# A change to a kernel

A Trainium2 kernel in raw Bass. Each change is traced through the code before it is run; then its result is given, and at the end why.

## The inputs

From the reference program:

~~~python
D_MODEL = 2048
BATCH = 1
SEQ = 512
DEPTH = 1
N_META = 16
W_A = D_MODEL
H_A = 16
HD_A = W_A // H_A
CONV_A = 4
LRU_C = 8.0
W_B = D_MODEL
CONV_B = 31
EPS = 1e-6
SPLIT_SIZES = (W_A, W_A, W_B, W_B, W_B, D_MODEL, D_MODEL)
N_IN = sum(SPLIT_SIZES)
SPLIT_IDX = tuple(int(v) for v in np.cumsum(SPLIT_SIZES)[:-1])
kernel_name = "hybrid_rglru_conformer_conv_block"
_drawn_inputs = setup_inputs
def setup_inputs(seed: int = 0) -> dict:
    key = jax.random.key(seed)
    ks = jax.random.split(key, 24)
    f32 = jnp.float32
    nrm = lambda k, shape, s: (jax.random.normal(k, shape, f32) * s).astype(f32)
    x = jax.random.normal(ks[0], (BATCH, SEQ, D_MODEL), f32)
    meta = nrm(ks[1], (N_META, D_MODEL), 1.0)
    norm_g = 1.0 + nrm(ks[2], (DEPTH, D_MODEL), 0.05)
    w_in = nrm(ks[3], (DEPTH, D_MODEL, N_IN), D_MODEL ** -0.5)
    conv_a_w = nrm(ks[4], (DEPTH, CONV_A, W_A), CONV_A ** -0.5)
    conv_a_b = nrm(ks[5], (DEPTH, W_A), 0.02)
    w_rg = nrm(ks[6], (DEPTH, H_A, HD_A, HD_A), HD_A ** -0.5)
    b_rg = nrm(ks[7], (DEPTH, W_A), 0.02)
    w_ig = nrm(ks[8], (DEPTH, H_A, HD_A, HD_A), HD_A ** -0.5)
    b_ig = nrm(ks[9], (DEPTH, W_A), 0.02)
    a_c = jax.random.uniform(ks[10], (DEPTH, W_A), f32, 0.9, 0.999)
    s = a_c ** (1.0 / LRU_C)
    lru_lambda = jnp.log(s) - jnp.log1p(-s)
    conv_b_w = nrm(ks[11], (DEPTH, CONV_B, W_B), CONV_B ** -0.5)
    conv_b_b = nrm(ks[12], (DEPTH, W_B), 0.02)
    ln_b_g = 1.0 + nrm(ks[13], (DEPTH, W_B), 0.05)
    ln_b_b = nrm(ks[14], (DEPTH, W_B), 0.02)
    w_proj_a = nrm(ks[15], (DEPTH, W_A, D_MODEL), W_A ** -0.5)
    w_proj_b = nrm(ks[16], (DEPTH, W_B, D_MODEL), W_B ** -0.5)
    w_out = nrm(ks[17], (DEPTH, D_MODEL, D_MODEL), D_MODEL ** -0.5)
    final_g = 1.0 + nrm(ks[18], (D_MODEL,), 0.05)
    return {"x": x, "meta": meta, "norm_g": norm_g, "w_in": w_in,
            "conv_a_w": conv_a_w, "conv_a_b": conv_a_b, "w_rg": w_rg, "b_rg": b_rg,
            "w_ig": w_ig, "b_ig": b_ig, "lru_lambda": lru_lambda,
            "conv_b_w": conv_b_w, "conv_b_b": conv_b_b, "ln_b_g": ln_b_g, "ln_b_b": ln_b_b,
            "w_proj_a": w_proj_a, "w_proj_b": w_proj_b, "w_out": w_out, "final_g": final_g}
def setup_inputs(seed=0):
    import zlib
    import numpy as np
    out = dict(_drawn_inputs(seed))
    spreads = {}
    factors = {'norm_g': 2.763,
     'b_rg': 32.829,
     'b_ig': 26.697,
     'conv_b_b': 8.0,
     'ln_b_g': 4.932,
     'ln_b_b': 8.0}
    for name, (base, spread) in spreads.items():
        noise = np.random.default_rng([zlib.crc32(name.encode()), seed]).standard_normal(out[name].shape)
        drawn = base * np.exp(spread * noise) if base else spread * noise
        out[name] = __import__('jax').numpy.asarray(drawn.astype(out[name].dtype))
    for name, factor in factors.items():
        out[name] = (out[name] * factor).astype(out[name].dtype)
    return out
~~~

## The kernel

This version passes the check below. Parts that the changes do not touch are left out, as marked.

~~~python
from contextlib import ExitStack
import concourse.bass as bass
from concourse import mybir
ALU = mybir.AluOpType
ACT = mybir.ActivationFunctionType
F32 = mybir.dt.float32
F32R = mybir.dt.float32r
ds = bass.ds
P = 128
EPS = 1e-6
LRU_C = 8.0
BODY = 16
RING = 2
# ... lines 14 to 23 left out
class Steps:
    def __init__(self, engine, semaphore):
        self.engine, self.semaphore, self.base, self.n = engine, semaphore, 0, 0
# ... lines 27 to 32 left out
    def at(self, base):
        self.base, self.n = base, 0
    def total(self):
        assert isinstance(self.base, int)
        return self.base + self.n
def hybrid_trunk(nc, x, x_channels, meta_channels, parameters, w_in, w_rg, w_ig, w_proj_a, w_proj_b, w_out,
                 final_g, kernel_a, kernel_b, conv_spill, gated_a_spill, out):
    D = x.shape[2]
    SEQ = x.shape[1]
# ... lines 42 to 44 left out
    HS = SEQ // 2
    KH = D // P // 2
# ... lines 47 to 52 left out
    PAIRS = CT // 2
# ... lines 54 to 63 left out
    with ctx:
        def sb(name, shape, dt=F32):
            return ctx.enter_context(nc.sbuf_tensor(name, shape, dt))
        def sem(name):
            return ctx.enter_context(nc.semaphore(name))
        x_hi, x_lo = sb("x_hi", [P, CT, T], F32R), sb("x_lo", [P, CT, T], F32R)
        t_hi, t_lo = sb("t_hi", [P, 4, KH, HS], F32R), sb("t_lo", [P, 4, KH, HS], F32R)
        y_hi, y_lo = (t[:, :, :, :].rearrange("p b j n -> p (b j n)").rearrange("p (k s) -> p k s", k=CT)
                      for t in (t_hi, t_lo))
        raw = sb("raw", [P, RING, 1024])
        w_hi, w_lo = sb("w_hi", [P, RING, 1024], F32R), sb("w_lo", [P, RING, 1024], F32R)
        raw_v, w_hi_v, w_lo_v = (t[:, :, :].rearrange("p s (k n) -> p s k n", k=4) for t in (raw, w_hi, w_lo))
        def cut_slots(s):
# ... lines 77 to 79 left out
            return [x_part[:, r:r + 4, META + HS:].rearrange("p r (h n) -> p r h n", h=2) for x_part in (x_hi, x_lo)]
# ... lines 81 to 90 left out
        rec = xa_pad[:, :, 4:]
        conv_a = work(2, T)
        inp = work(2, T)
        decay = work(2, T)
        sig_gb = work(2, T)
        yb_pad = work(2, KB - 1 + T)
        conv_b = work(2, SEQ)
        wide = sb("wide", [P, D])
        gate_raw = wide[:, 0:512].rearrange("p (g h j) -> p g h j", g=2, h=2)
        silu_sa = wide[:, 512:512 + 2 * SEQ].rearrange("p (t s) -> p t s", t=2)
        pairs = wide[:, :].rearrange("p (s t n) -> p s t n", s=2, t=2)
        meta_x, meta_squares = (wide[:, n * CT * META:(n + 1) * CT * META].rearrange("p (j m) -> p j m", j=CT)
                                for n in range(2))
        squares = wide[:, 512:].rearrange("p (n s) -> p n s", n=3)
        params = sb("params", [P, CT, COLS])
        lru_cols, conv_cols = sb("lru_cols", [P, 2, COLS]), sb("conv_cols", [P, 2, COLS])
        total = sb("total", [P, SEQ])
        average = sb("average", [P, P])
        stats = sb("stats", [P, 72])
        sums_a, sums_b = wide[:, 3 * SEQ:], region[:, (CT - 1) * SEQ:]
        assert used[0] <= (CT - 1) * SEQ
        with ExitStack() as branch_only:
            gate_hi, gate_lo = (branch_only.enter_context(nc.sbuf_tensor(n, [P, 2, 2, P], F32R))
                                for n in ("gate_hi", "gate_lo"))
            c_hi, c_lo = (branch_only.enter_context(nc.sbuf_tensor(n, [P, HALF], F32R)) for n in ("c_hi", "c_lo"))
        aux = sb("aux", [P, 2 * HS + 2 * SEQ])
        u2, u3 = (aux[:, n * HS:(n + 1) * HS] for n in range(2))
# ... lines 118 to 125 stand in the diff
        params_loaded, meta_loaded = sem("params_loaded"), sem("meta_loaded")
        x_loaded = [sem(f"x_loaded{n}") for n in range(PAIRS)]
        x_reloaded = [sem(f"x_reloaded{t}") for t in range(TT)]
        average_ready, eps_ready = sem("average_ready"), sem("eps_ready")
        lambda_abs, lambda_exp = sem("lambda_abs"), sem("lambda_exp")
        meta_squared, meta_summed, meta_mean, meta_rms, meta_normed, meta_hi, meta_lo = (
            sem(f"meta_{n}") for n in ("squared", "summed", "mean", "rms", "normed", "hi", "lo"))
        raw_x_hi, raw_x_lo = sem("raw_x_hi"), sem("raw_x_lo")
        x_squared, x_summed, x_mean, x_rms = sem("x_squared"), sem("x_summed"), sem("x_mean"), sem("x_rms")
        x_normed, norm_hi, norm_lo, norm_lo_pool = sem("x_normed"), sem("norm_hi"), sem("norm_lo"), sem("norm_lo_pool")
        sa_scaled, decay_columns_ready = sem("sa_scaled"), sem("decay_columns_ready")
        raw_loaded = [sem(f"raw_loaded{s}") for s in range(RING)]
        hi_ready, lo_ready, multiplied = sem("hi_ready"), sem("lo_ready"), sem("multiplied")
        xa_copied, conv_a_done, c_hi_ready, c_lo_ready = (
            sem("xa_copied"), sem("conv_a_done"), sem("c_hi_ready"), sem("c_lo_ready"))
        gate_loaded, gate_hi_ready, gate_lo_ready = (
            sem("gate_loaded"), sem("gate_hi_ready"), sem("gate_lo_ready"))
        gates_multiplied, gates_read = sem("gates_multiplied"), sem("gates_read")
        sa_sigmoid, sa_silu, decay_ready, root_ready = (
            sem("sa_sigmoid"), sem("sa_silu"), sem("decay_ready"), sem("root_ready"))
        ya_ready, ya_spilled = sem("ya_ready"), sem("ya_spilled")
        ya_loaded = [sem(f"ya_loaded{n}") for n in range(4)]
        ya_hi, ya_lo = sem("ya_hi"), sem("ya_lo")
        t_summed, t_hi_ready, t_lo_ready = sem("t_summed"), sem("t_hi_ready"), sem("t_lo_ready")
        gb_sigmoid, vb_gated = sem("gb_sigmoid"), sem("vb_gated")
        conv_b_done, conv_b_spilled = sem("conv_b_done"), sem("conv_b_spilled")
        summed, mean_ready = sem("summed"), sem("mean_ready")
        total_cleared = sem("total_cleared")
        block_loaded = [sem(f"block_loaded{n}") for n in range(4)]
        s2_ready, s3_ready, s4_ready = (sem(f"s{n}_ready") for n in range(2, 5))
        s1_summed = [sem(f"s1_summed{n}") for n in range(2)]
        seeded, u2_ready, u3_ready = sem("seeded"), sem("u2_ready"), sem("u3_ready")
        c11_ready, c12_ready, c21_ready, c22_ready = (sem(f"c{n}_ready") for n in (11, 12, 21, 22))
        o_gated, o_spilled = sem("o_gated"), [sem(f"o_spilled{n}") for n in range(2)]
        sb_silu, yb_ready, yb_t_ready, yb_t_spilled = (
            sem("sb_silu"), sem("yb_ready"), sem("yb_t_ready"), sem("yb_t_spilled"))
        ln_loaded, ln_centred, ln_squared = sem("ln_loaded"), sem("ln_centred"), sem("ln_squared")
        centred_spilled, yb_n1_ready, yb_t2_ready = sem("centred_spilled"), sem("yb_n1_ready"), sem("yb_t2_ready")
        var_ready, std_ready, rstd_ready = sem("var_ready"), sem("std_ready"), sem("rstd_ready")
        ln_scaled, ln_silu = sem("ln_scaled"), sem("ln_silu")
        operand_loaded = [sem(f"operand_loaded{n}") for n in range(7)]
        operand_hi, operand_lo = sem("operand_hi"), sem("operand_lo")
        p_ready = sem("p_ready")
        merged_summed = [sem(f"merged_summed{s}") for s in range(2)]
        merged_loaded = [sem(f"merged_loaded{g}") for g in range(PAIRS)]
        merged_hi, merged_ready = sem("merged_hi"), sem("merged_ready")
        g_loaded = sem("g_loaded")
        last_multiplied, gained = sem("last_multiplied"), sem("gained")
        residual_added, out_squared, out_summed, out_rms, out_rstd = (
            sem("residual_added"), sem("out_squared"), sem("out_summed"), sem("out_rms"), sem("out_rstd"))
        out_ready, out_stored = [sem(f"out_ready{h}") for h in range(2)], sem("out_stored")
        act_done, dve_done = sem("act_done"), sem("dve_done")
        NORM_TILES = {5: range(0, 3), 6: range(3, 5), 8: range(5, 8), 9: range(8, 12), 10: range(12, CT)}
        LO_BY_DVE = 3
        STD = 3
        NX = 3 * PAIRS - STD
        NV = NX + PAIRS
        C0 = PAIRS * BODY
        W0 = C0 + 4 * STD
        A0 = W0 + 7 * NX
        B0 = A0 + 4 * PAIRS
        O0 = B0 + 7 * PAIRS
        MA, MB, SB, PA, PB = range(5)
        A11, S1, S2, A12, S3, A22, S4 = range(7)
        UNIT = (S1, S2, A12, S3, A11, A22, S4)
        LAST_UNITS = (NX - 1, NV - 1)
# ... lines 192 to 217 left out
        def winograd_operands(v):
            one, two = (blocks[:, 2 * (v % 2) + h] for h in range(2))
# ... lines 220 to 225 left out
        def token_operand(q):
            if q in (A11, A12, S4):
                k, t = (0 if q == A11 else KH), META + (HS if q == S4 else 0)
                return [part[:, k:k + KH, t:t + HS] for part in (x_hi, x_lo)]
# ... lines 230 to 243 left out
        yb_spill = nc.dram_tensor("yb_operand", (7, P, KH, HS), F32, kind="Internal").ap()
        m_spill = nc.dram_tensor("m_spill", (CT, P, SEQ), F32, kind="Internal").ap()
        OUT_STREAM = [divmod(n - n // 4, 8) if n % 4 < 3 else (LAST, n // 4) for n in range(2 * BODY)]
        assert LAST == 3
        block = ctx.enter_context(nc.Block())
        @block.sync
        def _(sp):
            def body(b, sources, x_too=False):
                for p, source in enumerate(sources):
                    if x_too and p < 4:
                        for n in (2 * p, 2 * p + 1):
                            sp.dma_start(channels[:, 2 * n:2 * n + 2, :], x_channels[:, 2 * n:2 * n + 2, :])\
                                .then_inc(x_loaded[n], 16)
                    wait(sp, lo_ready, plus(b * BODY, p + 1 - RING))
                    width = source.shape[2]
                    to = raw[:, p % RING, :].rearrange("p (k n) -> p k n", n=width)
                    sp.dma_start(to, source).then_inc(raw_loaded[p % RING], 16)
            def columns(view, start):
                return [view[:, 4 * q:4 * q + 4, ds(start, 256)] for q in range(4)]
            def branch_body(i, x_too=False):
                body(i, [c for col in (COL_XA, COL_SA, COL_GB, COL_VB)
                         for c in columns(w_in_v, plus(i * 256, col))], x_too)
            sp.dma_start(meta_x, meta_channels).then_inc(meta_loaded, 16)
            sp.dma_start(params[:, :, :], parameters).then_inc(params_loaded, 16)
            branch_body(0, x_too=True)
            with sp.Fori(1, PAIRS) as i:
                branch_body(i)
            def load_chunk(n, source):
                k = 2 * raw_count(n) - 2 + slot(n)
# ... lines 273 to 279 stand in the diff
                    sp.wait_ge(lo_ready, chunk(NV - 1, S3) + 1)
                else:
                    sp.wait_ge(lo_ready, n + 1 - RING)
                width = source.shape[2]
                sp.dma_start(raw[:, k % RING, :].rearrange("p (k n) -> p k n", n=width), source)\
                    .then_inc(raw_loaded[k % RING], 16)
            def load_blocks(v, h):
                if v < 2:
                    if v == 0:
                        sp.wait_ge(ya_ready, CT)
                    else:
                        sp.wait_ge(vb_gated, CT)
                        sp.wait_ge(conv_b_spilled, 16 * PAIRS)
                        sp.wait_ge(summed, CT)
# ... lines 294 to 299 stand in the diff
                sp.dma_start(blocks[:, b], w_source(w_of(v))[h]).then_inc(block_loaded[b], 16)
            def load_ya(n):
                q = (S1, S2, S3, A22)[n]
                if n == 0:
                    sp.wait_ge(ya_spilled, 16 * PAIRS)
                sp.wait_ge(multiplied, chunk(NX - 1, q) + 1)
                j = y_place(4 * n)
                sp.dma_start(y_lo[:, j:j + 4, :].bitcast(F32), gated_a_spill[4 * n:4 * n + 4].rearrange("t p s -> p t s"))\
                    .then_inc(ya_loaded[n], 16)
            def load_operand(q):
                if q in (A11, A12, S4):
                    sp.wait_ge(multiplied, A0)
                    for s in range(2):
                        sp.wait_ge(o_spilled[s], spills((SB + 1) * PAIRS + s))
                else:
                    sp.wait_ge(multiplied, B0 - 4 + (S1, S2, S3, A22).index(q) + 1)
                    sp.wait_ge(yb_t_spilled, 32 * PAIRS)
                sp.dma_start(token_operand(q)[1].bitcast(F32), yb_spill[spilled_block(q)])\
                    .then_inc(operand_loaded[q], 16)
            for n in range(C0, W0):
                load_chunk(n, w_in_v[:, 4 * (n % 4):4 * (n % 4) + 4, ds(COL_MA + 256 * ((n - C0) // 4), 256)])
                if n == C0 + 4:
                    load_blocks(0, 0)
                    load_blocks(0, 1)
# ... lines 324 to 334 stand in the diff
                if m in (16, 20):
                    for h in range(2):
                        load_blocks(NX + (m - 16) // 4, h)
            for q in (S1, S2, S3, A22):
                load_operand(q)
            for v in range(NX + 2, NV):
                load_blocks(v, 0)
                load_blocks(v, 1)
                if v == NX + 4:
                    load_chunk(O0, w_out_v[:, 0:2, 0:512])
            for i, (n, g) in enumerate(OUT_STREAM):
                if i:
                    load_chunk(O0 + i, w_out_v[:, 2 * g:2 * g + 2, n * 512:(n + 1) * 512])
            for t in range(TT):
                for h in range(2):
                    sp.wait_ge(out_ready[h], t + 1)
                    sp.dma_start(out_v[t][:, h * D // 2:(h + 1) * D // 2], tokens[:, t, h * D // 2:(h + 1) * D // 2])\
                        .then_inc(out_stored, 16)
            sp.wait_ge(out_stored, 16 * 2 * TT)
        @block.gpsimd
        def _(pool):
            pool.memset(average[:, :], 1.0 / D).then_inc(average_ready, 1)
            def load_gates(i):
                wait(pool, gate_lo_ready, i)
                for g, w in enumerate((w_rg, w_ig)):
                    pool.dma_start(gate_raw[:, g], w[0, ds(2 * i, 2)].rearrange("h p j -> p h j"))\
                        .then_inc(gate_loaded, 16)
# ... lines 362 to 369 left out
            def pair_rows(dram, i):
                return dram[2 * i:2 * i + 2].rearrange("t p s -> p t s")
            def spill_o(w):
                (kind, i), o, done = divmod(w, PAIRS), o_slots[:, w % 2], o_spilled[w % 2]
                if kind in (MA, MB):
                    pool.wait_ge(o_gated, w + 1)
                    if w >= STD:
                        pool.wait_ge(c11_ready, w - STD + 1)
                        pool.wait_ge(c21_ready, w - STD + 1)
                    pool.dma_start(pair_rows(spill[kind], i), o).then_inc(done, 16)
                elif kind == SB:
                    pool.wait_ge(yb_ready, i + 1)
                    pool.dma_start(yb_spill[B11, :, i, :], o[:, 0, 0:HS]).then_inc(done, 16)
                    pool.dma_start(yb_spill[B21:B21 + 2, :, i, :].rearrange("b p n -> p b n"),
                                   o[:, 1, :].rearrange("p (b n) -> p b n", b=2)).then_inc(done, 16)
                elif kind == PA:
                    pool.wait_ge(p_ready, i + 1)
                    pool.dma_start(pair_rows(m_spill, i), o).then_inc(done, 16)
                else:
                    pool.wait_ge(p_ready, PAIRS + i + 1)
                    if i == 0:
                        for n in range(2):
                            pool.wait_ge(o_spilled[n], spills(PB * PAIRS + n))
                    pool.dma_start(pair_rows(m_spill, i), o, accum_op=ALU.add).then_inc(done, 16)
            def add_a22(v):
                pool.wait_ge(block_loaded[2 * (v % 2)], 16 * (v // 2 + 1))
                pool.dma_start(blocks[:, 2 * (v % 2), :, P:], w_source(w_of(v))[1][:, :, P:], accum_op=ALU.add)\
# ... lines 397 to 403 stand in the diff
                pool.dma_start(ln, pair_rows(dram, i)).then_inc(ln_loaded, 16)
            def spill_centred(u):
                pool.wait_ge(ln_centred, u + 1)
                pool.dma_start(pair_rows(conv_spill, u), ln).then_inc(centred_spilled, 16)
            def load_sigmoid(kind, i):
                w = kind * PAIRS + i
                pool.wait_ge(o_spilled[w % 2], spills(w + 2))
                load_ln(spill[kind], i)
            def load_merged(g):
                q = (S1, S2, S3, A22)[g // 2]
                pool.wait_ge(multiplied, chunk(NV - 1, q) + 1)
                pool.wait_ge(o_spilled[g % 2], spills(PB * PAIRS + g + 2))
                j = y_place(2 * g)
                pool.dma_start(y_lo[:, j:j + 2, :].bitcast(F32), pair_rows(m_spill, g)).then_inc(merged_loaded[g], 16)
            for j in range(1, CT):
                pool.wait_ge(x_squared, j + 1)
                wait(pool, x_summed, j - 1)
                pool.tensor_tensor(total[:, :], total[:, :], squares[:, j % 3, :], ALU.add).then_inc(x_summed, 1)
            pool.wait_ge(meta_lo, 1)
            load_gates(0)
            for j in range(LO_BY_DVE, CT):
                pool.wait_ge(norm_hi, j + 1)
                pool.tensor_tensor(x_lo[:, j, META:T], channels[:, j, :], x_hi[:, j, META:T].bitcast(F32),
                                   ALU.subtract).then_inc(norm_lo_pool, 1)
            with pool.Fori(1, PAIRS) as i:
                load_gates(i)
                spill_ya(i + -1)
                spill_conv(i)
            spill_ya(PAIRS - 1)
# ... lines 433 to 440 left out
            for w in range(STD, 5 * PAIRS):
# ... lines 442 to 464 left out
                elif kind == PA:
                    load_sigmoid(MA if i < PAIRS - 1 else MB, (i + 1) % PAIRS)
                elif kind == PB and i < PAIRS - 1:
# ... lines 468 to 480 left out
        def _(pe):
# ... lines 482 to 509 left out
            def product(v, q, bank, more):
# ... lines 511 to 515 left out
                def passes(weights, parts, first, last):
                    for k in range(KH):
                        for part in parts:
                            ins = pe.matmul(psum[:, bank, 0:HS], weights[:, k // 2, k % 2, :], operand[part][:, k, :],
# ... lines 520 to 528 left out
            def first_product(v):
# ... lines 530 to 532 left out
                elif NX <= v < NX + 2:
# ... lines 534 to 537 left out
            def unit(v):
# ... lines 539 to 545 left out
                if v == 1:
                    pe.wait_ge(summed, CT)
                    pe.wait_ge(average_ready, 1)
                    pe.matmul(psum[:, 7, :], average[:, :], total[:, :], start=True, stop=True).then_inc(mean_ready, 1)
                if v == PAIRS + 2:
                    pe.wait_ge(summed, 2 * CT)
                    pe.matmul(psum[:, 6, :], average[:, :], total[:, :], start=True, stop=True).then_inc(var_ready, 1)
# ... lines 553 to 572 left out
            def branch_body(i, first=False):
# ... lines 574 to 578 left out
                if first:
                    pe.wait_ge(x_summed, CT - 1)
                    pe.matmul(psum[:, 7, :], average[:, :], total[:, :], start=True, stop=True).then_inc(x_mean, 1)
# ... lines 582 to 608 left out
            for w in range(STD):
                if w == 1:
                    pe.wait_ge(vb_gated, CT)
                elif w == 2:
# ... lines 613 to 618 left out
            for i in range(PAIRS):
# ... lines 620 to 622 left out
                elif i == 1:
                    pe.wait_ge(ln_scaled, PAIRS)
                elif i in (2, 3):
# ... lines 626 to 668 left out
        def _(act):
            steps = Steps(act, act_done)
            def cut_hi(b, p):
# ... lines 672 to 674 left out
                act.activation(w_hi[:, p % RING, :], raw[:, p % RING, :], ACT.Copy).then_inc(hi_ready, 1)
# ... lines 676 to 688 left out
            def raw_tiles(p):
# ... lines 690 to 697 left out
                for j in range(4 * p, 4 * p + 4):
                    wait(act, x_summed, j - 3)
                    act.activation(squares[:, j % 3, :] if j else total[:, :], channels[:, j, :], ACT.Square)\
# ... lines 701 to 796 left out
            def chunk_hi(n):
                act.wait_ge(raw_loaded[slot(n)], 16 * raw_count(n))
                act.wait_ge(multiplied, chunk_free(n))
                act.activation(w_hi[:, slot(n), :], raw[:, slot(n), :], ACT.Copy).then_inc(hi_ready, 1)
            def cut_hi_of(v, q):
# ... lines 802 to 805 left out
                elif q in (A12, A22):
                    act.wait_ge(block_loaded[two], 16 * (v // 2 + 1))
                elif q == S1:
                    act.wait_ge(s1_summed[v % 2], 16 * (v // 2 + 1))
                else:
                    act.wait_ge({S2: s2_ready, S3: s3_ready, S4: s4_ready}[q], v + 1)
# ... lines 812 to 824 left out
            def bank(v, n):
                return psum[:, 3 * (w_of(v) % 2) + n, 0:HS]
            def gate_of(v):
                return {MA: ACT.Sigmoid, MB: ACT.Sigmoid, SB: ACT.Silu, PB: ACT.Copy}[w_of(v) // PAIRS]
            def seed(v):
# ... lines 830 to 832 left out
                elif NX <= v < NX + 2:
# ... lines 834 to 843 left out
            def gate_c11(v):
# ... lines 845 to 847 left out
                act.activation(o_slots[:, w % 2, 0, 0:HS], bank(v, 0), gate_of(v)).then_inc(c11_ready, 1)
            def gate_c21(v):
                w = w_of(v)
                act.wait_ge(multiplied, chunk(v, A22) + 1)
                wait(act, o_spilled[w % 2], spills(w))
                act.activation(o_slots[:, w % 2, 1, 0:HS], bank(v, 1), gate_of(v)).then_inc(c21_ready, 1)
            def gate_rest(v):
                w = w_of(v)
                if w < PA * PAIRS:
                    act.wait_ge(c22_ready, v + 1)
                    act.wait_ge(c12_ready, v + 1)
                    rest = o_slots[:, w % 2, :, HS:]
                    act.activation(rest, rest, gate_of(v)).then_inc(sb_silu if w >= SB * PAIRS else o_gated, 1)
# ... lines 861 to 872 left out
                act.activation(hi, lo.bitcast(F32), ACT.Copy).then_inc(operand_hi, 1)
            def unit(v):
                last, follows = v in LAST_UNITS, v not in (0, NX)
                for p, q in enumerate(UNIT):
                    if p == 0 and follows:
                        read_u3(v - 1)
                    if p == 1:
                        seed(v)
                    if p == 2 and follows:
                        gate_c21(v - 1)
                    if p == 4:
                        if follows:
                            gate_rest(v - 1)
                        if 2 <= v < PAIRS + 2:
                            square_ln(v - 2)
                    if p == 5:
                        read_u2(v)
                        if SB * PAIRS < w_of(v) < PA * PAIRS:
                            silu_ln(w_of(v) - SB * PAIRS - 1)
                    if p == 6:
                        gate_c11(v)
                    if v == PAIRS + 3 and p == 3:
                        act.wait_ge(var_ready, 1)
                        act.activation(psum[:, 6, :], psum[:, 6, :], ACT.Sqrt, bias=eps).then_inc(std_ready, 1)
                    if v == NX and p in (0, 2, 4):
                        operand_hi_of({0: S2, 2: S3, 4: A22}[p])
                    if q != A11:
# ... lines 900 to 905 stand in the diff
                act.activation(y_hi[:, j:j + 4, :], y_lo[:, j:j + 4, :].bitcast(F32), ACT.Copy).then_inc(ya_hi, 1)
            def merged_cut_hi(g):
                act.wait_ge(merged_loaded[g], 16)
                j = y_place(2 * g)
                act.activation(y_hi[:, j:j + 2, :], y_lo[:, j:j + 2, :].bitcast(F32), ACT.Copy).then_inc(merged_hi, 1)
            act.wait_ge(eps_ready, 1)
            act.activation(stats[:, 33:34], eps, ACT.Sqrt)
            act.wait_ge(meta_loaded, 16)
            act.activation(meta_squares, meta_x, ACT.Square).then_inc(meta_squared, 1)
            act.wait_ge(meta_mean, 1)
            act.activation(psum[:, 6, 0:META], psum[:, 6, 0:META], ACT.Sqrt, bias=eps).then_inc(meta_rms, 1)
            act.wait_ge(params_loaded, 16)
            first_body()
            with act.Fori(1, PAIRS) as i:
                steps.at(2 * i)
                branch_body(i)
            for n in range(C0, W0):
                p = n - C0
                chunk_hi(n)
                if p == 2:
                    t_hi_of(KH - 1)
                if p in (5, 9):
                    gate_std(p // 4 - 1)
            cut_hi_of(0, A11)
# ... lines 930 to 943 stand in the diff
                if m in (14, 18, 22):
                    operand_hi_of((A11, A12, S4)[(m - 14) // 4])
            cut_hi_of(NX, A11)
            operand_hi_of(S1)
            for v in range(NX, NV):
                unit(v)
            read_u3(NV - 1)
            def square_rows(n, t):
                act.wait_ge(residual_added, 4 * n + t + 1)
                act.activation(psum[:, 4 * (n % 2) + t, :], tokens[:, t, n * 512:(n + 1) * 512], ACT.Square,
                               accum_out=sum_sq[:, 4 * t + n:4 * t + n + 1]).then_inc(out_squared, 1)
            for i, (n, g) in enumerate(OUT_STREAM):
                act.wait_ge(raw_loaded[slot(O0 + i)], 16 * raw_count(O0 + i))
                if n == LAST:
                    act.wait_ge(multiplied, O0)
                    to = x_hi[:, 2 * g:2 * g + 2, META:]
                else:
                    act.wait_ge(multiplied, O0 + 8 * n + g + 1 - RING if i >= RING else O0 - 3 + i)
                    to = w_hi[:, g % RING, :].rearrange("p (k n) -> p k n", k=2)
                act.activation(to, raw[:, slot(O0 + i), :].rearrange("p (k n) -> p k n", k=2), ACT.Copy)\
                    .then_inc(hi_ready, 1)
                if i == 1:
                    gate_c21(NV - 1)
                if i < 2:
                    merged_cut_hi(2 * i)
                    merged_cut_hi(2 * i + 1)
                elif i < 6:
# ... lines 971 to 985 left out
        def _(dve):
            steps = Steps(dve, dve_done)
            def cut_lo(b, p):
                dve.wait_ge(hi_ready, plus(b * BODY, p + 1))
                dve.tensor_tensor(w_lo[:, p % RING, :], raw[:, p % RING, :], w_hi[:, p % RING, :].bitcast(F32),
# ... lines 991 to 1013 left out
            def add_total(i):
                for t in range(2):
                    dve.wait_ge(conv_b_done, plus(2 * i, t - 1))
                    wait(dve, summed, plus(2 * i, t - 2))
                    dve.tensor_tensor(total[:, :], total[:, :], conv_b[:, t, :], ALU.add).then_inc(summed, 1)
            def half(view, h):
                return view[:, h * HS:(h + 1) * HS]
            def t_sums(j):
# ... lines 1022 to 1026 left out
                n1 = steps(dve.tensor_tensor(half(sums_a, 0), half(sums_a, 0), half(sums_a, 1), ALU.subtract))
# ... lines 1028 to 1030 left out
                steps.done(n1)
                t2 = steps(dve.tensor_tensor(half(sums_b, 1), half(sums_b, 1), half(sums_a, 0), ALU.add))
                steps.done(t2)
                dve.tensor_tensor(half(sums_b, 0), half(sums_b, 0), half(sums_b, 1), ALU.subtract)\
                    .then_inc(t_summed, 1)
            def t_lo_of(j):
                for n, (b, sums) in enumerate(((T_N1, sums_a), (T_T4, sums_b))):
# ... lines 1038 to 1072 left out
            def first_body():
# ... lines 1074 to 1084 left out
                one_step(dve.reciprocal(total[:, :], psum[:, 7, :]))
# ... lines 1086 to 1103 left out
                for t in range(2):
                    dve.tensor_tensor(psum[:, 4 + t, :], psum[:, 4 + t, :], total[:, :], ALU.mult)\
# ... lines 1106 to 1115 left out
                one_step(dve.memset(total[:, :], 0.0))
# ... lines 1117 to 1182 left out
            def chunk_lo(n):
                dve.wait_ge(hi_ready, n + 1)
                dve.tensor_tensor(w_lo[:, slot(n), :], raw[:, slot(n), :], w_hi[:, slot(n), :].bitcast(F32),
# ... lines 1186 to 1203 left out
            def sum_s4(v):
                a11, a21, a12, a22 = winograd_operands(v)
                dve.wait_ge(s2_ready, v + 1)
                dve.tensor_tensor(a12, a12, a11, ALU.add).then_inc(s4_ready, 1)
            def bank(v, n):
                return psum[:, 3 * (w_of(v) % 2) + n, 0:HS]
            def read_c22(v):
# ... lines 1211 to 1213 left out
                wait(dve, o_spilled[w % 2], spills(w))
                dve.tensor_tensor(o_slots[:, w % 2, 1, HS:], u3, bank(v, 2), ALU.subtract).then_inc(c22_ready, 1)
            def read_c12(v):
                w = w_of(v)
                dve.wait_ge(multiplied, chunk(v, S4) + 1)
                dve.wait_ge(u2_ready, v + 1)
                dve.tensor_tensor(o_slots[:, w % 2, 0, HS:], u2, bank(v, 2), ALU.add).then_inc(c12_ready, 1)
            def over_tiles(n):
                return psum[:, n:n + 1, :].broadcast_to([P, 2, SEQ])
            def centre(u):
                dve.wait_ge(ln_loaded, 16 * (u + 1))
                dve.tensor_tensor(ln, ln, over_tiles(7), ALU.subtract).then_inc(ln_centred, 1)
            def add_squares(u):
                dve.wait_ge(ln_squared, u + 1)
                for t in range(2):
                    dve.wait_ge(summed, CT + 2 * u + t)
                    dve.tensor_tensor(total[:, :], total[:, :], ln[:, t, :], ALU.add).then_inc(summed, 1)
            def scale_ln(i):
                dve.wait_ge(ln_loaded, 16 * (PAIRS + i + 1))
                dve.tensor_tensor(ln, ln, over_tiles(6), ALU.mult).then_inc(ln_scaled, 1)
            def gate_yb(i):
                w = SB * PAIRS + i
                dve.wait_ge(ln_silu, 2 * i + 2)
                dve.wait_ge(sb_silu, i + 1)
                dve.wait_ge(c11_ready, w - STD + 1)
                dve.wait_ge(c21_ready, w - STD + 1)
                dve.tensor_tensor(o_slots[:, w % 2], o_slots[:, w % 2], ln, ALU.mult).then_inc(yb_ready, 1)
# ... lines 1241 to 1253 stand in the diff
                    dve.wait_ge(yb_n1_ready, i + 1)
                    dve.tensor_tensor(t2, r22, n1, ALU.add).then_inc(yb_t2_ready, 1)
                    dve.wait_ge(yb_t2_ready, i + 1)
                    dve.tensor_tensor(t4, r21, t2, ALU.subtract).then_inc(yb_t_ready, 1)
            def gate_pa(i):
                dve.wait_ge(ln_loaded, 16 * (2 * PAIRS + i + 1))
                dve.wait_ge(multiplied, A0 + 4 * i + 4)
                w, b = PA * PAIRS + i, PA_BANKS[i % 4]
                dve.wait_ge(o_spilled[w % 2], spills(w))
                dve.tensor_tensor(o_slots[:, w % 2], ln, psum[:, b:b + 2, :], ALU.mult).then_inc(p_ready, 1)
            def gate_pb(v):
                i, w = v - NX, w_of(v)
                dve.wait_ge(ln_loaded, 16 * (3 * PAIRS + i + 1))
                for done in (c11_ready, c21_ready, c12_ready):
                    dve.wait_ge(done, v + 1)
                dve.tensor_tensor(o_slots[:, w % 2], o_slots[:, w % 2], ln, ALU.mult).then_inc(p_ready, 1)
            def operand_lo_of(q):
                dve.wait_ge(operand_hi, SWITCH_ORDER.index(q) + 1)
                hi, lo = token_operand(q)
                dve.tensor_tensor(lo, lo.bitcast(F32), hi.bitcast(F32), ALU.subtract).then_inc(operand_lo, 1)
            def ya_cut_lo(n):
                dve.wait_ge(ya_hi, n + 1)
                j = y_place(4 * n)
                dve.tensor_tensor(y_lo[:, j:j + 4, :], y_lo[:, j:j + 4, :].bitcast(F32),
                                  y_hi[:, j:j + 4, :].bitcast(F32), ALU.subtract).then_inc(ya_lo, 1)
            def unit(v):
                last, follows = v in LAST_UNITS, v not in (0, NX)
                i = w_of(v) - SB * PAIRS - 1 if v < NX else -1
                for p, q in enumerate(UNIT):
                    if p == 0 and follows:
                        read_c22(v - 1)
                    if p == 3 and follows:
                        read_c12(v - 1)
                    if q != A11:
# ... lines 1288 to 1293 stand in the diff
                        centre(v - 2)
                    if p == 0:
                        sum_s3(v)
                    if p == 2:
                        sum_s4(v)
                    if p == 3 and 0 <= i < PAIRS:
                        scale_ln(i)
                    if p == 4:
                        if v > NX:
                            gate_pb(v - 1)
                    if p == 5:
                        if 2 <= v < PAIRS + 2:
                            add_squares(v - 2)
                        if 0 <= i < PAIRS:
                            gate_yb(i)
                            yb_t_sums(i, False)
                    if p == 6:
                        if not last:
                            sum_s2(v + 1)
                        if 0 <= i < PAIRS:
                            yb_t_sums(i, True)
                        if v == 1:
                            dve.wait_ge(mean_ready, 1)
                            dve.memset(total[:, :], 0.0).then_inc(total_cleared, 1)
                            dve.wait_ge(total_cleared, 1)
                        if v == PAIRS + 4:
                            dve.wait_ge(std_ready, 1)
                            dve.reciprocal(psum[:, 6, :], psum[:, 6, :]).then_inc(rstd_ready, 1)
# ... lines 1322 to 1343 left out
            def norm_tiles(p):
                for j in NORM_TILES[p]:
                    dve.scalar_tensor_tensor(channels[:, j, :], channels[:, j, :], params[:, j, NORM_G:NORM_G + 1],
                                             total[:, :], ALU.mult, ALU.mult).then_inc(x_normed, 1)
                    if 1 <= j <= LO_BY_DVE:
                        tile_lo(j - 1)
            def unscaled_xa():
# ... lines 1351 to 1353 left out
                for t in range(2):
                    steps(dve.tensor_copy(xa_pad[:, t, 4:4 + META], psum[:, 2 * t, 0:META]))
                    steps(dve.tensor_tensor(xa_pad[:, t, 4 + META:4 + HALF], psum[:, 2 * t, META:HALF],
                                            total[:, 0:HALF - META], ALU.mult))
                    dve.tensor_tensor(xa_pad[:, t, 4 + HALF:], psum[:, 2 * t + 1, 0:HALF], total[:, HALF - META:],
                                      ALU.mult).then_inc(xa_copied, 1)
                steps.done(steps.total())
# ... lines 1361 to 1390 left out
                .then_inc(meta_normed, 1)
            dve.wait_ge(meta_hi, 1)
            dve.tensor_tensor(x_lo[:, :, 0:META], meta_x, x_hi[:, :, 0:META].bitcast(F32), ALU.subtract)\
                .then_inc(meta_lo, 1)
            first_body()
            start = steps.total()
            with dve.Fori(1, PAIRS) as i:
                steps.at(plus(i * PER_BRANCH_BODY, start - PER_BRANCH_BODY))
                branch_body(i)
                assert steps.n == PER_BRANCH_BODY, steps.n
            steps.at(start + (PAIRS - 1) * PER_BRANCH_BODY)
            TAPS[:] = [2, 3, 3, 3, 3, 3, 3, 3, 3, 3, 2, 0]
            assert sum(TAPS) == KB
            taps = [None, None]
            for n in range(C0, W0):
                p = n - C0
                chunk_lo(n)
                if p == 0:
                    one_step(dve.tensor_copy(conv_cols[:, :, :], lru_cols[:, :, :]))
                    t_sums(KH - 1)
                conv_b_taps(PAIRS, p, taps)
                if p == 4:
                    t_lo_of(KH - 1)
            cut_lo_of(0, A11)
            sum_s2(0)
            add_total(PAIRS)
            for v in range(NX):
# ... lines 1418 to 1425 stand in the diff
                if m == 1:
                    read_c12(NX - 1)
                if m == 2:
                    scale_ln(PAIRS - 1)
                if m == 4:
                    gate_yb(PAIRS - 1)
                    yb_t_sums(PAIRS - 1, False)
                    yb_t_sums(PAIRS - 1, True)
                if m % 4 == 2 and m > 4:
                    gate_pa(m // 4 - 1)
                if m in (14, 18, 22):
                    operand_lo_of((A11, A12, S4)[(m - 14) // 4])
            cut_lo_of(NX, A11)
            gate_pa(PAIRS - 1)
            sum_s2(NX)
            operand_lo_of(S1)
            for v in range(NX, NV):
                unit(v)
            read_c22(NV - 1)
            for i, (n, g) in enumerate(OUT_STREAM):
                dve.wait_ge(hi_ready, O0 + i + 1)
                hi, lo = ((w[:, 2 * g:2 * g + 2, META:] for w in (x_hi, x_lo)) if n == LAST else
                          (w[:, g % RING, :].rearrange("p (k n) -> p k n", k=2) for w in (w_hi, w_lo)))
                dve.tensor_tensor(lo, raw[:, slot(O0 + i), :].rearrange("p (k n) -> p k n", k=2), hi.bitcast(F32),
                                  ALU.subtract).then_inc(lo_ready, 1)
                if i < 2:
                    merged_cut_lo(2 * i)
                    merged_cut_lo(2 * i + 1)
                elif i < 6:
# ... lines 1455 to 1507 left out
~~~

## The check

Each version is built for the chip and then run in the instruction-level simulator with its race detector on. The run must end, and the outputs must be finite and agree with the reference within bounds. A version can fail by a data race, a semaphore race, a deadlock, NaN or inf, wrong values, a read of memory that it has not written, or a refusal by the build. The simulator fills memory that was never written with NaN and refuses most reads of bytes that still belong to an earlier tile.

## Change 1, to the kernel above

~~~diff
--- before.py
+++ after.py
@@ -118,8 +118,10 @@
         ln = aux[:, 2 * HS:].rearrange("p (t s) -> p t s", t=2)
         blocks = region[:, :].rearrange("p (b k n) -> p b k n", b=4, k=KH)
         sums3 = raw[:, 0, :].rearrange("p (k n) -> p k n", k=KH)
-        t_yb = [raw[:, 1, :].rearrange("p (b n) -> p b n", b=4)[:, 2 * h:2 * h + 2] for h in range(2)]
-        t_yb_last = [t.rearrange("p (b n) -> p b n", b=2) for t in (total[:, :], aux[:, 0:2 * HS])]
+        def t_yb(i):
+            at = raw[:, 1, :].rearrange("p (b n) -> p b n", b=4) if i < PAIRS - 2 else \
+                blocks[:, 2, 4 * (i - PAIRS + 2):4 * (i - PAIRS + 2) + 4, :]
+            return [at[:, 2 * h:2 * h + 2] for h in range(2)]
         psum = ctx.enter_context(nc.psum_tensor("psum", [P, 8, 512], F32))
         sum_sq, rms, rstd = stats[:, 0:16], stats[:, 16:24], stats[:, 24:32]
         eps = stats[:, 32:33]
@@ -273,7 +275,7 @@
                 if n == A0:
                     sp.wait_ge(lo_ready, chunk(NX - 1, S3) + 1)
                 elif n == A0 + 1:
-                    sp.wait_ge(yb_t_spilled, 32 * (PAIRS - 1))
+                    sp.wait_ge(yb_t_spilled, 32 * (PAIRS - 2))
                 elif n == O0:
                     sp.wait_ge(lo_ready, B0)
                 elif n == O0 + 1:
@@ -294,6 +296,8 @@
                         sp.wait_ge(t_lo_ready, 2 * KH)
                 elif h == 0:
                     sp.wait_ge(s4_ready, v - 1)
+                    if v == NX:
+                        sp.wait_ge(yb_t_spilled, 32 * PAIRS)
                 else:
                     sp.wait_ge(lo_ready, chunk(v - 2, S4) + 1)
                 b = 2 * (v % 2) + h
@@ -324,11 +328,16 @@
             for v in range(1, NX):
                 load_blocks(v, 0)
                 load_blocks(v, 1)
-            for m in range(4 * PAIRS):
+            def load_pa(m):
                 load_chunk(A0 + m, w_pa_v[:, 4 * (m % 4):4 * (m % 4) + 4, 256 * (m // 4):256 * (m // 4) + 256])
-                if m == 1:
-                    for n in range(4):
-                        load_ya(n)
+            load_ya(0)
+            load_pa(1)
+            load_ya(1)
+            load_pa(0)
+            load_ya(2)
+            load_ya(3)
+            for m in range(2, 4 * PAIRS):
+                load_pa(m)
                 if m == 10:
                     for q in (A11, A12, S4):
                         load_operand(q)
@@ -397,7 +406,7 @@
                     .then_inc(s1_summed[v % 2], 16)
             def spill_t_yb(i):
                 pool.wait_ge(yb_t_ready, 2 * i + 2)
-                for h, t in enumerate(t_yb if i < PAIRS - 1 else t_yb_last):
+                for h, t in enumerate(t_yb(i)):
                     b = T_BLOCKS + 2 * h
                     pool.dma_start(yb_spill[b:b + 2, :, i, :].rearrange("b p n -> p b n"), t).then_inc(yb_t_spilled, 16)
             def load_ln(dram, i):
@@ -900,6 +909,8 @@
                         cut_hi_of(v, q)
                     elif not last:
                         cut_hi_of(v + 1, A11)
+                    elif v == NX - 1:
+                        ya_cut_hi(0)
             def ya_cut_hi(n):
                 act.wait_ge(ya_loaded[n], 16)
                 j = y_place(4 * n)
@@ -930,14 +941,13 @@
             gate_std(STD - 1)
             for v in range(NX):
                 unit(v)
-            ya_cut_hi(0)
             read_u3(NX - 1)
             for m in range(4 * PAIRS):
-                if m == 1:
-                    gate_c21(NX - 1)
                 chunk_hi(A0 + m)
                 if m < 3:
                     ya_cut_hi(m + 1)
+                if m == 0:
+                    gate_c21(NX - 1)
                 if m == 2:
                     gate_rest(NX - 1)
                     silu_ln(PAIRS - 1)
@@ -1241,13 +1251,13 @@
             def yb_t_sums(i, second):
                 o = o_slots[:, (SB * PAIRS + i) % 2]
                 (r11, r12), (r21, r22) = ([half(o[:, t, :], h) for h in range(2)] for t in range(2))
-                (n1, t3), (t4, t2) = ([t[:, n] for n in range(2)] for t in (t_yb if i < PAIRS - 1 else t_yb_last))
+                (n1, t3), (t4, t2) = ([t[:, n] for n in range(2)] for t in t_yb(i))
                 if not second:
                     dve.wait_ge(yb_ready, i + 1)
-                    if i < PAIRS - 1:
+                    if i < PAIRS - 2:
                         wait(dve, yb_t_spilled, 32 * i)
                     else:
-                        dve.wait_ge(var_ready, 1)
+                        dve.wait_ge(s4_ready, NX - 1)
                     dve.tensor_tensor(n1, r11, r12, ALU.subtract).then_inc(yb_n1_ready, 1)
                     dve.tensor_tensor(t3, r12, r22, ALU.subtract).then_inc(yb_t_ready, 1)
                 else:
@@ -1288,6 +1298,8 @@
                         cut_lo_of(v, q)
                     elif not last:
                         cut_lo_of(v + 1, A11)
+                    elif v == NX - 1:
+                        ya_cut_lo(0)
                     if v == NX and p in (0, 2, 4):
                         operand_lo_of({0: S2, 2: S3, 4: A22}[p])
                     if p == 1 and 2 <= v < PAIRS + 2:
@@ -1418,8 +1430,6 @@
                 unit(v)
             read_c22(NX - 1)
             for m in range(4 * PAIRS):
-                if m == 0:
-                    ya_cut_lo(0)
                 chunk_lo(A0 + m)
                 if m < 3:
                     ya_cut_lo(m + 1)
~~~

### Trace

1. The hunks, in the diff's order, with D=2048, CT=16, PAIRS=8, KH=8, HS=256, STD=3, NX=21, NV=29.
   - `t_yb` becomes a function: `raw` slot 1 for i<6, and `blocks[:, 2, 0:4]` and `blocks[:, 2, 4:8]` for i=6 and 7. `t_yb_last` (`total`, `aux`) goes.
   - `load_chunk(A0+1)`: the wait on `yb_t_spilled` falls from 224 to 192.
   - `load_blocks(NX, 0)`: gains a wait for `yb_t_spilled` 256.
   - SP order becomes ya0, pa1, ya1, pa0, ya2, ya3, then pa2 onward.
   - `spill_t_yb` uses `t_yb(i)`.
   - ACT: `ya_cut_hi(0)` moves into unit 20 at p=4, and `gate_c21(20)` moves to the end of m=0.
   - DVE: `yb_t_sums` waits on `yb_t_spilled` only for i<6; i=6 and 7 wait for `s4_ready` 20. `ya_cut_lo(0)` moves into unit 20 at p=4.

2. Shapes. `region` splits as `b=4, k=KH` and holds CT·SEQ = 8192 columns, so each block is 8×256. `blocks[:, 2, 0:4, :]` is [P,4,256], and its halves are [P,2,256], the same as the `raw` slot 1 halves. i=6 takes rows 0 to 3 and i=7 rows 4 to 7, which are disjoint. The operands are fp32 SBUF views starting at partition 0, legal for DVE and for the Pool DMA.

3. Is block 2 free when i=6 is written? Block 2 belongs to odd units, last v=19. Unit 20 uses blocks 0 and 1, and `sum_s2(v + 1)` is skipped for the last unit. `dve.wait_ge(s4_ready, NX - 1)` is 20, which means `sum_s4(19)` has finished. On DVE that follows the S1 and S2 lo cuts of unit 19, whose `hi_ready` waits put the ACT cuts before them. The S1 accumulate DMA precedes those cuts through `s1_summed`. The block is free.

4. Can the next load of block 2 run over the sums? `load_blocks(21, 0)` waits for `yb_t_spilled` 32·8 = 256, the total of all sixteen DMAs (two per i, 16 each). No other increment exists, so only full completion meets it, and the overwrite is safe. Could it hang? i=7's sums are issued by DVE at m==4, after chunk A0+4, and SP stands at m=16 by then. Pool's call site for `spill_t_yb` is in the left-out lines, so nothing can be claimed of its exact place.

5. Does the moved `ya_cut_hi(0)` make a cycle? It waits `ya_loaded[0]`. SP issues `load_ya(0)` after `multiplied >= chunk(20, S1)+1`. S1 is cut at p=0 of unit 20, before p=4, on both engines, so PE can reach it. DVE's `ya_cut_lo(0)` at p=4 waits for `ya_hi` 1, and ACT's p=4 needs only `c22_ready` and `c12_ready` of v=19, issued at DVE p=0 and p=3. No cycle. The order of `ya_cut` calls stays 0,1,2,3, so the counts agree.

6. SP order: `load_pa(1)` fills `raw` slot 1 and increments `raw_loaded[1]`; `load_pa(0)` fills slot 0 after `lo_ready >= chunk(20, S3)+1`. The semaphores are per slot, so swapping them confuses no count. `load_ya(1)` needs S2 of unit 20 multiplied, which depends on no PA chunk. `gate_c21(20)` after `ya_cut_hi(1)` waits for A22 of unit 20 multiplied, likewise independent of PA chunks. No hang appears.

7. Now `sp.wait_ge(yb_t_spilled, 32 * (PAIRS - 2))`, 192. It is meant to say that spills i=0 to 5 have finished reading `raw` slot 1. Which increments can meet it? Taking `w_of(v)` = v+3 for v<NX, i = v−14: unit 19 makes i=5 and unit 20 makes i=6. For i=5, DVE does `wait(dve, yb_t_spilled, 32 * i)`, 160, so i=0 to 4 are complete when spill 5 is issued. Its two DMAs bring 160 to 192.

8. Is spill 6 held until 192 is reached? In the old code DVE waited for 192 before i=6's sums. The new branch `if i < PAIRS - 2` excludes i=6, which waits there only for `s4_ready` 20. After that `yb_t_ready` reaches 14 and `spill_t_yb(6)` issues two DMAs into the same semaphore. Nothing printed makes Pool wait for spill 5: `spill_t_yb` waits only on `yb_t_ready`, and `load_ln` has no wait of its own.

9. Could another chain order it? `gate_yb(6)` waits `ln_silu`, `sb_silu`, `c11_ready` and `c21_ready`. Those lead to `o_spilled` and `ln_loaded`, other semaphores. The `o_spilled` needed for w=22 is that of w=20. Does SP's own wait come before spill 6? DVE p=5 of unit 20 follows `ya_cut_lo(0)`, hence `load_ya(0)`; but SP issues that before it executes the 192 wait, so i=6's sums are not after the wait. The two are unordered.

10. Consequence: spills 5 and 6 may be in flight together on one semaphore. From 160, spill 5 can contribute some of its 32 and spill 6 the rest, reaching 192 with a spill 5 DMA still reading slot 1. The Trainium skill's DMA page says exactly this: two DMAs in flight on one semaphore can satisfy a count before the earlier has landed, and one queue does not order their completion. SP would then load chunk A0+1 over `raw` slot 1 under that read.

11. Did the old form have the same hole? The old wait was 224, for i=0 to 6. Spill 7 needed DVE at m==4, after chunk A0+4, which SP loaded only after passing that wait. Spill 6 followed DVE's own wait for 192. So only spills 0 to 6 could meet it, and the old wait was unambiguous. The new one loses both orderings for i=6.

12. Weighing. The block 2 reuse, the new order of the ya and pa loads, and the moved cuts close. The fault met first is the 192 wait on `yb_t_spilled`, which increments of spill 5 or spill 6 can meet. In time, spill 5 probably ends long before, so values would be right, and no deadlock is expected; the detector judges order rather than timing. The remaining doubt is a wait in the left-out Pool lines. The forecast is a semaphore race at that wait.

Verdict before the run: it fails with a semaphore race (chance of passing: 17 in 100).

### Result

The version failed with a semaphore race.

~~~text
SemaphoreRace: Pool (I-852) increments semaphore 195:yb_t_spilled from 192 to 208 and is not ordered after SP (I-345)'s wait for it >= 192, which can be met by Pool (I-845) (incremented it to 176), Pool (I-846) (incremented it to 192) and also by Pool (I-846) (incremented it to 192) and this update: on hardware the wait may pass after either.
~~~

## Trying a fix

Steps 7 to 10 already found this fault. I-345 is SP's wait for 192 before chunk A0+1, counted by I-845 (to 176) and I-846 (to 192), the spill for i=5. I-852, 192 to 208, is the first DMA for i=6, which nothing holds behind that spill.

~~~diff
--- before.py
+++ after.py
@@ -407,4 +407,6 @@
             def spill_t_yb(i):
                 pool.wait_ge(yb_t_ready, 2 * i + 2)
+                if i == PAIRS - 2:
+                    pool.wait_ge(yb_t_spilled, 32 * i)
                 for h, t in enumerate(t_yb(i)):
                     b = T_BLOCKS + 2 * h
~~~

Pool now issues the i=6 DMAs only after 192, so their increments are ordered after every increment that SP's wait counted; i=7 follows in Pool's order. The new wait needs only spills Pool has already issued, so it should add no cycle, and the counts stay. The remaining risk is what the race hid: the reuse of block 2, the wait for 256 before unit 21's load, or left-out Pool order that makes that wait hang. Chance of passing: 82 in 100.

The patched version passed the check.

The run confirms that holding the i=6 spill behind 192 closes the race, and that Pool's wait does not hang; it was not run on a chip. The patch cures the fault and leaves the whole change in place. It gives up the overlap of spills 5 and 6, and Pool's later work waits there too. That Pool issues the spills in order of i is a guess at left-out lines. No hunk of the change was tested alone.

## Why change 1 failed

In the passing kernel SP waited for 224: DVE's wait ordered spill 6 after 192, and spill 7 followed chunk A0+4, loaded after SP's wait.

An increment that a wait did not count is safe when it is ordered after the wait or after the increments that the wait counted. The Trainium skill's DMA page gives the reason: SDMA engines finish independently, so DMAs sharing a semaphore can fill a count early. A chip could overwrite slot 1 under spill 5's read (not run).

The trace in hindsight. The forecast was right, and steps 7 to 10 decided it. Step 4's "SP stands at m=16 by then" is false as worded: chunk A0+16 waits for `lo_ready` A0+15, so SP reaches its wait at m=16 only after DVE has passed m==4, and there is still no hang. Step 11's "loses both orderings for i=6" overstates: in the old form spill 6 had only the ordering after 192, and the ordering after SP's wait was spill 7's.

Step 3 named only the S1 and S2 cuts; the A11 cut of unit 19 precedes on DVE's queue too. Steps 6 and 7 rested on left-out definitions of `slot` and `w_of`, and step 9 on the left-out `spills`. The doubt about a left-out Pool wait is settled by the message. The patched version keeps the block 2 reuse and the reordered loads, so together they hold in the simulator.

To carry over. When a change drops a wait between DMAs that share one semaphore, list for every remaining partial-count wait which later increments can now be in flight before it passes, and check that each is ordered after it or after the increments that it counts.
